# A change to a kernel

A Trainium2 kernel in raw Bass. Each change is traced through the code before it is run; then its result is given, and at the end why.

## The inputs

From the reference program:

~~~python
D_MODEL = 1024
BATCH = 1
SEQ = 256
DEPTH = 1
DEC_BATCH = 8
DEC_SEQ = 4
PAST_LEN = 2048
PAGE_SIZE = 128
GDN_HEADS = 8
GDN_DK = 128
GDN_DV = 128
GDN_CONV = 4
GDN_CHUNK = 64
QK_W = GDN_HEADS * GDN_DK
V_W = GDN_HEADS * GDN_DV
QKV_W = 2 * QK_W + V_W
CONF_DIM = D_MODEL
CONF_WIDTH = 31
MEM_LEN = 256
XA_HEADS = 4
XA_DH = D_MODEL // XA_HEADS
N_EXPERTS = 32
TOP_K = 4
D_FF = D_MODEL
SWIGLU_ALPHA = 1.702
SWIGLU_LIMIT = 7.0
SPLITS = (QKV_W, QKV_W + V_W, QKV_W + V_W + GDN_HEADS, QKV_W + V_W + 2 * GDN_HEADS,
          QKV_W + V_W + 2 * GDN_HEADS + 2 * CONF_DIM)
N_IN = SPLITS[-1] + 2 * D_MODEL
kernel_name = "hybrid_gdn_conformer_memxattn_moe_step"
~~~

The reference program's inputs, by name, type and shape:

~~~text
x_prompt: float32 [1, 256, 1024]
x_sample: float32 [8, 4, 1024]
mem_prompt: float32 [1, 256, 1024]
state_gdn: float32 [1, 8, 8, 128, 128]
state_gdn_conv: float32 [1, 8, 3, 3072]
state_conf_conv: float32 [1, 8, 30, 1024]
cache_mem_k: float32 [1, 8, 256, 4, 256]
cache_mem_v: float32 [1, 8, 256, 4, 256]
norm_mix: float32 [1, 1024]
w_in: float32 [1, 1024, 8208]
gdn_conv_w: float32 [1, 4, 3072]
gdn_a_log: float32 [1, 8]
gdn_dt_bias: float32 [1, 8]
gdn_norm: float32 [1, 128]
gdn_o: float32 [1, 1024, 1024]
conf_conv_w: float32 [1, 31, 1024]
conf_conv_b: float32 [1, 1024]
conf_ln_g: float32 [1, 1024]
conf_ln_b: float32 [1, 1024]
conf_pw2: float32 [1, 1024, 1024]
conf_pw2_b: float32 [1, 1024]
w_out: float32 [1, 1024, 1024]
norm_xa: float32 [1, 1024]
norm_mem: float32 [1, 1024]
xa_q: float32 [1, 1024, 1024]
xa_kv: float32 [1, 1024, 2048]
xa_o: float32 [1, 1024, 1024]
norm_ffn: float32 [1, 1024]
router_w: float32 [1, 1024, 32]
router_b: float32 [1, 32]
moe_w1: float32 [1, 32, 1024, 2048]
moe_b1: float32 [1, 32, 2048]
moe_w2: float32 [1, 32, 1024, 1024]
moe_b2: float32 [1, 32, 1024]
norm_final: float32 [1024]
~~~

## The kernel

This version passes the check below. Parts that the changes do not touch are left out, as marked.

~~~python
from contextlib import ExitStack
import concourse.bass as bass
from concourse import mybir
F32 = mybir.dt.float32
I32 = mybir.dt.int32
BF16 = mybir.dt.bfloat16
ALU = mybir.AluOpType
ACT = mybir.ActivationFunctionType
AX = mybir.AxisListType.X
P = 128
D = 1024
KC = D // P
SEQ, NB, DT = 256, 8, 4
NS = NB * DT
T = SEQ + NS
TT = (T + P - 1) // P
TROWS = [P, P, NS]
H = 8
GC = 4
QC = 3 * H
GM = GC - 1
GLEN = GM + SEQ + NB * (GM + DT)
CW = 31
CM = CW - 1
CLEN = CM + SEQ + NB * (CM + DT)
ML = 256
XH, XC = 4, 2
E, TOPK = 32, 4
FC = D // P
CAP = 64
LEVELS = 7
RING = 12
PCOL = 256
EPI = 12
def build(nc, d):
    with ExitStack() as ctx:
        def sb(name, shape, dt=F32):
            return ctx.enter_context(nc.sbuf_tensor(name, shape, dt))
        def sem(name):
            return ctx.enter_context(nc.semaphore(name))
        bank = [ctx.enter_context(nc.psum_tensor(f"bank{i}", [P, 512], F32)) for i in range(8)]
# ... lines 42 to 49 left out
        NPT = 10
# ... lines 51 to 54 left out
        w_router = sb("w_router", [P, KC, E])
        ring = sb("ring", [P, RING, 2048])
        xT = sb("xT", [P, KC, T])
        hT = sb("hT", [P, KC, T])
        arena = sb("arena", [P, 19200])
        SC = sb("SC", [P, 3, T])
        sg = sb("sg", [P, 2, T])
        rounds = sb("rounds", [1, 2, E], I32)
        A_QKV, A_Z = 0, QC * GLEN
        A_CV = A_Z + KC * T
        A_SA = A_CV + KC * CLEN
        A_SB = A_SA + KC * T
        assert A_SB + KC * T <= 19200
        def at(off, *shape):
            n = 1
            for s in shape:
                n *= s
            v = arena[:, off:off + n]
            if len(shape) == 2:
                return v.rearrange("p (a b) -> p a b", a=shape[0])
            if len(shape) == 3:
                return v.rearrange("p (a b c) -> p a b c", a=shape[0], b=shape[1])
            return v
# ... lines 78 to 87 left out
        VEC = {}
# ... lines 89 to 93 left out
        def vec(name, k):
            return prm[:, VEC[name] + k:VEC[name] + k + 1]
        def gdn_w(j, c):
            return prm[:, GW + QC * j + c:GW + QC * j + c + 1]
        def conf_w(j, c):
            r = KC * j + c
            r = r if r < 124 else r + 4
            return prm[:, CWO + r:CWO + r + 1]
        def cols(w, j):
            return w[0].rearrange("(k p) n -> p k n", p=P)[:, :, PCOL * j:PCOL * (j + 1)]
        def cols_at(w, c0):
            return w[0].rearrange("(k p) n -> p k n", p=P)[:, :, c0:c0 + PCOL]
        NQKV, NV = QC * P, H * P
        C_Z, C_A = NQKV, NQKV + NV
        C_GLU = C_A + 2 * H
        C_GATE = C_GLU + 2 * D
        W = d["w_in"]
# ... lines 111 to 124 left out
        PRE = len(pieces)
        def dense(n):
            return ring[:, n % RING, :].rearrange("p (k n) -> p k n", k=KC)
        def wide(n):
            return ring[:, n % RING, :].rearrange("p (k n) -> p k n", k=2)
        w_here = [sem(f"w_here{i}") for i in range(RING)]
        w_free = sem("w_free")
# ... lines 132 to 152 left out
        p_made, pg_made, xg_done, xg_evac, gate_made, sigm_made = [
            sem(n) for n in ["p_made", "pg_made", "xg_done", "xg_evac", "gate_made", "sigm_made"]]
        act_made, ysb_made, yt_done, ytok_evac, cg_done, cg_evac = [
            sem(n) for n in ["act_made", "ysb_made", "yt_done", "ytok_evac", "cg_done", "cg_evac"]]
        scat_done, scat_add, ex_self, ex_pe, ex_dve, ex_actv = [
            sem(n) for n in ["scat_done", "scat_add", "ex_self", "ex_pe", "ex_dve", "ex_actv"]]
        lo_made, hi_made, gates_made, gates_T_done, gates_T_made, b2_done = [
            sem(n) for n in ["lo_made", "hi_made", "gates_made", "gates_T_done", "gates_T_made", "b2_done"]]
        b2_added, ld_b2, xlo_evac, yhi_evac, ylo_made, cgl_made = [
            sem(n) for n in ["b2_added", "ld_b2", "xlo_evac", "yhi_evac", "ylo_made", "cgl_made"]]
        tr_free = [sem(f"tr_free{i}") for i in range(2)]
        proj_free = [sem(f"proj_free{i}") for i in range(4)]
        def chain(eng, s):
            n = {}
            def link(ins, signal=None, value=None):
                to = s if signal is None else signal
                n[to.name] = n.get(to.name, 0) + 1
                ins.then_inc(to, 1)
                eng.wait_ge(to, n[to.name] if value is None else value)
            return link
        in_jobs = []
# ... lines 174 to 178 left out
        PAR_ROWS = [73, 96, 124, 124] + [128] * 6
# ... lines 180 to 197 left out
        N_IN_JOBS = len(in_jobs)
        N_CONF_JOBS, N_GDN_JOBS = 2, 6
        def view(b, rows, n, shape):
            v = bank[b][0:rows, 0:n]
            if shape is None:
                return v
            if len(shape) == 2:
                return v.rearrange("p (a b) -> p a b", a=shape[0])
            return v.rearrange("p (a b c) -> p a b c", a=shape[0], b=shape[1])
        J_GLU, J_QKV, J_Z, J_GATE, J_PW2, J_O, J_OUT, J_KV, J_XQ, J_XO = 0, 16, 40, 48, 64, 72, 80, 88, 96, 104
        NP_GLU, NP_QKV, NP_Z, NP_GATE, NP_PW2, NP_O, NP_OUT = 0, 8, 20, 24, 32, 36, 40
        NP_KV, NP_XQ, NP_CACHE, NP_XO = 44, 52, 56, 72
        def job_ready(eng, j):
            eng.wait_ge(proj_done, j + 1)
        def job_left(eng, j):
            eng.wait_ge(proj_free[j % 4], j // 4 + 1)
        def proj_bank(j):
            return bank[j % 4][:, 0:T]
        def s4(ap):
            return ap.rearrange("p (b s) -> p b s", s=DT)
        def conf_new(c):
            return conf_hist[:, c, :, CM:CM + DT]
        hflat = hT[:, :, :].rearrange("p k t -> p (k t)")
        w3 = TT * P
        G = {}
# ... lines 223 to 239 left out
        def small3(i):
            return small[:, i:i + 24].rearrange("p (t n) -> p t n", t=TT)
# ... lines 242 to 255 left out
        def half(off, *shape):
            n = 1
            for x in shape:
                n *= x
            v = arena[:, off:off + (n + 1) // 2].bitcast(BF16)[:, 0:n]
            if len(shape) == 2:
                return v.rearrange("p (a b) -> p a b", a=shape[0])
            return v
        tok_hi, tok_lo = half(0, TT, D), half(1536, TT, D)
        logits, gates_, chosen, ties, run_a, run_b, place = [at(3072 + 96 * i, TT, E) for i in range(7)]
        top = at(3744, TT, 8)
        need = at(3768, 3)
        rounds_f = at(3776, 4, E)[0:1]
        ex_off = at(3904, E)
        ex_place = at(3936, TT)
        xg_hi, xg_lo = half(4096, KC, CAP), half(4352, KC, CAP)
        gate_, lin_, sig_ = at(4608, 512), at(5120, 512), at(5632, 512)
        act_ = at(6144, FC, CAP)
        y_hi, y_lo = half(6656, D)[0:CAP], half(7168, D)[0:CAP]
        cg_hi, cg_lo = half(7680, T)[0:CAP], half(7824, T)[0:CAP]
        onehot, pg = half(7968, TT, CAP), at(8064, TT, CAP)
        ex_xg_hi, ex_xg_lo = half(8256, KC, CAP), half(8512, KC, CAP)
        ex_act = at(8768, FC, CAP)
        ex_y_hi, ex_y_lo = half(9280, D)[0:CAP], half(9792, D)[0:CAP]
        ex_cg_hi, ex_cg_lo = half(10304, T)[0:CAP], half(10448, T)[0:CAP]
        ex_onehot, ex_pg = half(10592, TT, CAP), at(10688, TT, CAP)
# ... lines 282 to 289 left out
        XPE = {"gather": 1, "hidden": 2, "gates": 3, "output": 4, "scatter": 5}
        XDVE = {"onehot": 4, "xg": 9, "gate": 11, "act": 15, "cg": 16, "y": 18, "add": 19}
        XACT = {"xg": 1, "sig": 2, "cg": 3, "y": 4}
        XP, XD, XA = 4 + KC, 18 + KC, 4
        def at_least(eng, s, v):
            if not isinstance(v, int) or v > 0:
                eng.wait_ge(s, v)
        def w_slot(i):
            return (PRE + i) % RING
        def w_count(i):
            return 16 * ((PRE + i) // RING + 1)
        def high(ap):
            n = ap.shape[-1]
            return ap.bitcast(BF16)[:, 1:2 * n:2]
        def flat3(ap):
            return ap.rearrange("p k n -> p (k n)")
        def load_rounds(eng, e):
            return (eng.value_load(rounds[0:1, 0, bass.ds(e, 1)], min_val=0, max_val=(T - 1) // CAP),
                    eng.value_load(rounds[0:1, 1, bass.ds(e, 1)], min_val=0, max_val=E * (T - 1) // CAP))
        def bank_rows(eng, n, rows):
            eng.wait_ge(tr_done, n + 1)
            return bank[4 + n % 2][0:rows, :]
        PE_STEPS = (["rows", "turned"] + [f"{s}{l}" for l in range(1, LEVELS) for s in ("y", "z")]
                    + ["w", "vn0", "s1", "vn1", "sample", "vnt", "out"])
        DVE_STEPS = (["spread", "decay_in", "decayed", "xt0", "columns"] + [f"x{l}" for l in range(1, LEVELS)]
                     + ["qg", "vn0", "vn1", "vnT", "vn_s", "wide", "head"])
        ACT_STEPS = (["eg", "exp", "x0"] + [f"y{l}" for l in range(1, LEVELS)]
                     + ["nwt", "s1", "ws"])
        def step(eng, s, steps, h, name):
            eng.wait_ge(s, len(steps) * h + steps.index(name) + 1)
        tile_cols = [slice(0, P), slice(P, 2 * P), slice(2 * P, T)]
        def piece_read(n):
            if n >= NP_XO:
                return proj_done, J_XO + 2 * (n - NP_XO) + 2
            if n >= NP_CACHE + NB:
                return v_used, n - NP_CACHE - NB + 1
            if n >= NP_CACHE:
                return tr_done, 38 + 4 * (n - NP_CACHE + 1)
            if n >= NP_XQ:
                return proj_done, J_XQ + 2 * (n - NP_XQ) + 2
            if n >= NP_KV:
                return proj_done, J_KV + (n - NP_KV) + 1
            return proj_done, 2 * n + 2
        block = ctx.enter_context(nc.Block())
        @block.sync
        def _(sp):
            for n, src in enumerate(pieces):
                if n >= RING:
                    sp.wait_ge(*piece_read(n - RING))
                dst = ring[:, n % RING, :]
                sp.dma_start(dst.rearrange("p (k n) -> p k n", k=src.shape[1]), src).then_inc(w_here[n % RING], 16)
            w1 = d["moe_w1"][0].rearrange("e (k p) n -> p e k n", p=P)
            w2 = d["moe_w2"][0].rearrange("e (k p) n -> p e k n", p=P)
            def expert_in(e, ready):
                for i in range(EPI):
                    ready(i)
                    dst = ring[:, (PRE + i) % RING, :]
                    if i < KC:
                        sp.dma_start(dst, w1[:, e, i, :]).then_inc(w_here[(PRE + i) % RING], 16)
                    else:
                        f = 2 * (i - KC)
                        sp.dma_start(dst.rearrange("p (k n) -> p k n", k=2),
                                     w2[:, e, f:f + 2, :]).then_inc(w_here[(PRE + i) % RING], 16)
            expert_in(0, lambda i: sp.wait_ge(*piece_read(PRE + i - RING)))
            with sp.Fori(1, E) as e:
                expert_in(e, lambda i: sp.wait_ge(w_free, e * EPI - EPI + (i + 1)))
        @block.gpsimd
        def _(pool):
# ... lines 358 to 410 left out
            def load_states(h):
                pool.dma_start(states, d["state_gdn"][0, :, h].rearrange("b k v -> k b v")).then_inc(ld_state, 16)
# ... lines 413 to 430 left out
        def _(pe):
            mm, tp = nc.tensor.matmul, nc.tensor.transpose
            tr = [0]
            def turn(srcs, rows=None, step_=None):
                n = tr[0]
                tr[0] += 1
                if n >= 2:
                    pe.wait_ge(tr_free[n % 2], n // 2)
                c = 0
                for src, r in srcs:
                    m_ = src.shape[1]
                    last = tp(bank[4 + n % 2][0:m_, c:c + r], src, ident[0:r, 0:r])
                    c += r
                last.then_inc(tr_done, 1)
            sq = [0]
            def sum_squares(b, n=KC, cols_=T, lag=0):
                for k in range(n):
                    pe.wait_ge(sq_made, sq[0] + 1)
                    mm(bank[b][:, 0:cols_], ones[:, :], SC[:, sq[0] % 2, 0:cols_],
                       start=(k == 0), stop=(k == n - 1)).then_inc(sq_used, 1)
                    sq[0] += 1
            def piece(n):
                pe.wait_ge(w_here[n % RING], 16 * (n // RING + 1))
            def project(job, n0, pieces_, rhs):
                for p_ in range(pieces_):
                    piece(n0 + p_)
                    w = dense(n0 + p_)
                    for half in range(2):
                        j = job + 2 * p_ + half
                        if j >= 4:
                            job_left(pe, j - 4)
                        for k in range(KC):
                            last = mm(proj_bank(j), w[:, k, P * half:P * (half + 1)], rhs(k),
                                      start=(k == 0), stop=(k == KC - 1))
                        last.then_inc(proj_done, 1)
# ... lines 466 to 504 left out
            def l2_sums(n0, count):
                for n in range(n0, n0 + count):
                    if n >= 2:
                        pe.wait_ge(l2_read, n - 1)
                    sum_squares(4 + n % 2, 1)
# ... lines 510 to 515 left out
            def tiles(b, lhsT, rhs, n=TT, small=True):
                for t in range(n):
                    r = P if t < 2 or not small else NS
                    last = mm(bank[b][0:r, P * t:P * t + r], lhsT(t), rhs(t), start=True, stop=True)
                return last
            for h in range(H):
                D_ = lambda name: step(pe, g_dve, DVE_STEPS, h, name)
                A_ = lambda name: step(pe, g_act, ACT_STEPS, h, name)
# ... lines 524 to 621 left out
            def scores(u):
                h, t = u // 2, u % 2
                if u >= 2:
                    pe.wait_ge(xo_made, u - 1)
                for c in range(XC):
                    last = mm(bank[4 + u % 2][:, 0:ML], xq[:, XC * h + c, P * t:P * (t + 1)],
                              mem_kT[:, XC * h + c, :], start=(c == 0), stop=(c == XC - 1))
                last.then_inc(scores_done, 1)
# ... lines 630 to 644 left out
            NU = 2 * XH
# ... lines 646 to 714 left out
            def w_wait(e, i):
                pe.wait_ge(w_here[w_slot(i)], e * 16 + w_count(i))
            pe.wait_ge(gates_T_made, 1)
            pe.wait_ge(ld_b2, 16)
            for c in range(KC):
                if c >= 2:
                    pe.wait_ge(b2_added, c - 1)
                mm(bank[4 + c % 2][:, 0:T], b2_rows[:, P * c:P * (c + 1)], gates_T, start=True, stop=True).then_inc(b2_done, 1)
            def gather(hot, signal):
                for b, part in ((0, tok_hi), (3, tok_lo)):
                    for k in range(KC):
                        for t in range(TT):
                            r = TROWS[t]
                            last = mm(bank[b][:, CAP * k:CAP * (k + 1)], part[0:r, t, P * k:P * (k + 1)], hot[0:r, t, :],
                                      start=(k == 0 and t == 0), stop=(k == KC - 1 and t == TT - 1),
                                      skip_group_check=True)
                last.then_inc(signal, 1)
            def hidden(hi, lo, e, signal):
                for k in range(KC):
                    w_wait(e, k)
                    pe.wait_ge(lo_made, e * KC + (k + 1))
                    for f in range(2 * FC):
                        out = bank[1 + f // FC][:, CAP * (f % FC):CAP * (f % FC + 1)]
                        w_hi = high(ring[:, w_slot(k), P * f:P * (f + 1)])
                        mm(out, w_hi, hi[:, k, :], start=(k == 0 and f % FC == 0), stop=False, skip_group_check=True)
                        mm(out, w_hi, lo[:, k, :], start=False, stop=False, skip_group_check=True)
                        last = mm(out, w_lo[k][:, P * f:P * (f + 1)], hi[:, k, :], start=False,
                                  stop=(k == KC - 1 and f % FC == FC - 1), skip_group_check=True)
                    if signal is w_free or k == KC - 1:
                        last.then_inc(signal, 1)
            def output(a, e, signal):
                for i in range(4):
                    w_wait(e, KC + i)
                    for f in range(2 * i, 2 * i + 2):
                        for n in range(2):
                            o = 1024 * (f % 2) + 512 * n
                            last = mm(bank[6 + n][0:CAP, :], a[:, f, :], ring[:, w_slot(KC + i), o:o + 512],
                                      start=(f == 0), stop=(f == FC - 1))
                    if signal is w_free or i == 3:
                        last.then_inc(signal, 1)
            def turn_gates(pg_, signal):
                for t in range(TT):
                    r = TROWS[t]
                    last = (tp if t else mm)(bank[5][0:CAP, P * t:P * t + r], pg_[0:r, t, :], ident[0:r, 0:r])
                last.then_inc(signal, 1)
            def scatter(c, y, g_, signal):
                out = bank[4 + c % 2][:, 0:T]
                f_ = slice(P * c, P * (c + 1))
                mm(out, y[0][:, f_], g_[0], start=True, stop=False)
                mm(out, y[0][:, f_], g_[1], start=False, stop=False)
                mm(out, y[1][:, f_], g_[0], start=False, stop=True).then_inc(signal, 1)
            def extra(e, first):
                n, r0 = load_rounds(pe, e)
                with pe.If(n > 0):
                    with pe.Fori(0, n) as j:
                        r = pe.snap(r0 + j)
                        pe.wait_ge(xg_evac, e + 1)
                        pe.wait_ge(xlo_evac, e + 1)
                        if not first:
                            at_least(pe, scat_add, e * 8 - 8)
                            pe.wait_ge(ylo_made, e)
                        pe.wait_ge(ex_dve, r * XD + XDVE["onehot"])
                        gather(ex_onehot, ex_pe)
                        pe.wait_ge(ex_dve, r * XD + XDVE["xg"])
                        pe.wait_ge(ex_actv, r * XA + XACT["xg"])
                        hidden(ex_xg_hi, ex_xg_lo, e, ex_pe)
                        turn_gates(ex_pg, ex_pe)
                        pe.wait_ge(ex_dve, r * XD + XDVE["act"])
                        output(ex_act, e, ex_pe)
                        pe.wait_ge(ex_dve, r * XD + XDVE["y"])
                        for c in range(KC):
                            if c >= 2:
                                pe.wait_ge(ex_dve, r * XD + XDVE["add"] + c - 2)
                            scatter(c, (ex_y_hi, ex_y_lo), (ex_cg_hi, ex_cg_lo), ex_pe)
                        pe.wait_ge(ex_dve, r * XD + XD)
            def scatter_last(e):
                pe.wait_ge(cgl_made, e)
                pe.wait_ge(ylo_made, e)
                for c in range(KC):
                    if c >= 2:
                        pe.wait_ge(scat_add, e * 8 - 8 + (c - 1))
                    scatter(c, (y_hi, y_lo), (cg_hi, cg_lo), scat_done)
            def gates_last(e):
                pe.wait_ge(pg_made, e)
                at_least(pe, scat_add, e * 8 - 8)
                turn_gates(pg, cg_done)
            def expert(e, first, last_one):
                pe.wait_ge(xg_evac, e + 1)
                pe.wait_ge(xlo_evac, e + 1)
                hidden(xg_hi, xg_lo, e, w_free)
                if not first:
                    gates_last(e)
                if not last_one:
                    pe.wait_ge(p_made, e + 2)
                    gather(onehot, xg_done)
                if not first:
                    scatter_last(e)
                pe.wait_ge(act_made, e + 1)
                output(act_, e, w_free)
            pe.wait_ge(rounds_made, 1)
            pe.wait_ge(b2_added, KC)
            pe.wait_ge(p_made, 1)
            gather(onehot, xg_done)
            for e in (0, 1):
                extra(e, e == 0)
                expert(e, e == 0, False)
            with pe.Fori(2, E - 1) as e:
                extra(e, False)
# ... lines 823 to 833 left out
        def _(act):
            own = chain(act, act_self)
            A = nc.scalar.activation
            sq, root = [0], [0]
            def squares(src, n=KC, cols_=T):
                for k in range(n):
                    if sq[0] >= 2:
                        act.wait_ge(sq_used, sq[0] - 1)
                    A(SC[:, sq[0] % 2, 0:cols_], src(k), ACT.Square).then_inc(sq_made, 1)
                    sq[0] += 1
            def take_root(cols_=T):
                root[0] += 1
                act.wait_ge(root_in, root[0])
                A(SC[:, 2, 0:cols_], SC[:, 2, 0:cols_], ACT.Sqrt).then_inc(root_made, 1)
            def sigmoid(n, src, **kw):
                if n >= 2:
                    act.wait_ge(*sg_reader[n - 2])
                A(sg[:, n % 2, :], src, ACT.Sigmoid, **kw).then_inc(sig_made, 1)
            def read_bank(n, dst, shape, rows=P, w=512):
                act.wait_ge(tr_done, n + 1)
                A(dst, view(4 + n % 2, rows, w, shape), ACT.Copy).then_inc(tr_free[n % 2], 1)
            act.dma_start(st_x[:, 0:2, :], d["x_prompt"][0].rearrange("(t p) n -> p t n", p=P)).then_inc(ld_x, 16)
            act.dma_start(st_x[0:NS, 2, :], d["x_sample"].rearrange("b s n -> (b s) n")).then_inc(ld_x, 16)
# ... lines 857 to 887 left out
            def q_raw(c):
                j = J_QKV + c
                job_ready(act, j)
                if c == 0:
                    act.wait_ge(pads_made, 2)
                    act.wait_ge(tr_free[0], 11)
                A(qkv[:, c, GM:GM + SEQ], proj_bank(j)[:, 0:SEQ], ACT.Copy)
                A(gdn_hist[:, c, :, GM:GM + DT], s4(proj_bank(j)[:, SEQ:T]), ACT.Copy).then_inc(proj_free[j % 4], 1)
            for c in range(4):
                q_raw(c)
            for i in range(2):
                own(A(conf_rows[0:CM + NS, 512 * i:512 * i + 512], bank_rows(act, N_IN_JOBS + i, CM + NS), ACT.Copy),
                    tr_free[(N_IN_JOBS + i) % 2], (N_IN_JOBS + i) // 2 + 1)
            act.dma_start(d["out_conf_p"][0, 0], conf_rows[0:CM, :]).then_inc(st_conf_rows, 16)
# ... lines 902 to 937 left out
            def l2(n0, count, src):
                for n in range(n0, n0 + count + 1):
                    if n < n0 + count:
                        if n >= 2 * H:
                            pass
                        squares(lambda k: src(n), 1)
                    if n > n0:
                        act.wait_ge(l2_read, n)
                        A(sg[:, (n - 1) % 2, :], sg[:, (n - 1) % 2, :], ACT.Sqrt).then_inc(l2_root, 1)
# ... lines 947 to 949 left out
            for h in range(H):
                D_ = lambda name: step(act, g_dve, DVE_STEPS, h, name)
                P_ = lambda name: step(act, g_pe, PE_STEPS, h, name)
# ... lines 953 to 957 left out
                P_("turned")
                A(flat("x"), bank[6][:, 0:w3], ACT.Copy).then_inc(g_act, 1)
                for l in range(1, LEVELS):
                    n = w3 if l == 1 else 2 * P
                    P_(f"y{l}")
                    A(flat("y")[:, 0:n], bank[7][:, 0:n], ACT.Copy).then_inc(g_act, 1)
                P_("w")
                A(flat("nwt")[:, 0:T], bank[3][:, 0:T], ACT.Copy, scale=-1.0).then_inc(g_act, 1)
                P_("s1")
                A(s_one, bank[7][:, P:2 * P], ACT.Copy).then_inc(g_act, 1)
                P_("sample")
                A(w_q_s.rearrange("p b i s -> p (b i s)"), bank[4][:, 0:64], ACT.Copy).then_inc(g_act, 1)
            step(act, g_dve, DVE_STEPS, H - 1, "head")
            l2(2 * H, H, lambda n: qkv[:, n, 0:T])
# ... lines 972 to 981 left out
            for p_ in range(8):
                j = J_KV + p_
                job_ready(act, j)
                dst = (mem_k if p_ < 4 else mem_v)[:, :, PCOL * (p_ % 4):PCOL * (p_ % 4 + 1)]
                own(A(dst, bank[j % 4][:, :].rearrange("p (t n) -> p t n", t=2), ACT.Copy), proj_free[j % 4], j // 4 + 1)
                if p_ == 3:
                    act.dma_start(d["out_mem_k"][0, 0].rearrange("(t p) h e -> p t (h e)", p=P), mem_k[:, :, :]).then_inc(stores, 16)
# ... lines 989 to 992 left out
            for c in range(KC):
                j = J_XQ + c
                job_ready(act, j)
                A(xq[:, c, :], proj_bank(j), ACT.Copy).then_inc(proj_free[j % 4], 1)
            sc = XC ** -0.5 * P ** -0.5
            for u in range(2 * XH + 1):
# ... lines 999 to 1004 left out
                if u:
# ... lines 1006 to 1008 left out
                    A(xo[:, XC * h:XC * h + XC, P * t:P * (t + 1)],
                      bank[4 + v % 2][:, ML:2 * ML].rearrange("p (c n) -> p c n", c=XC), ACT.Copy).then_inc(xo_made, 1)
            for b in range(NB):
                for i in (1, 3):
# ... lines 1013 to 1016 left out
            act.wait_ge(s_scores, NB)
            A(probs[:, 0, :], bank[6][:, 0:ML], ACT.Copy).then_inc(sT_made, 1)
            u = 2 * XH
            act.wait_ge(max_made, u + 1)
# ... lines 1021 to 1023 left out
            act.wait_ge(v_used, NB)
            A(xo[:, :, SEQ:T], bank[5][:, 0:KC * NS].rearrange("p (c n) -> p c n", c=KC), ACT.Copy).then_inc(xo_made, 1)
            for j in range(J_XO + 4, J_XO + 8):
                job_left(act, j)
            squares(lambda k: xT[:, k, :])
            take_root()
            for i in (1, 3, 5):
                r = TROWS[i // 2]
                act.wait_ge(tr_done, 70 + i + 1)
                own(A(tok_hi[0:r, i // 2, 512:1024], bank[4 + i % 2][0:r, :], ACT.Copy), hi_made)
            act.wait_ge(max_made, 2 * XH + 2)
            own(A(gates_, gates_, ACT.Exp), exp_made)
            def extra(e, first):
                n, r0 = load_rounds(act, e)
                with act.If(n > 0):
                    with act.Fori(0, n) as j:
                        r = act.snap(r0 + j)
                        act.wait_ge(ex_pe, r * XP + XPE["gather"])
                        A(flat3(ex_xg_lo), bank[3][:, :], ACT.Copy).then_inc(ex_actv, 1)
                        act.wait_ge(ex_dve, r * XD + XDVE["gate"])
                        A(sig_, gate_, ACT.Sigmoid, scale=1.702).then_inc(ex_actv, 1)
                        act.wait_ge(ex_pe, r * XP + XPE["gates"])
                        A(ex_cg_hi, bank[5][0:CAP, 0:T], ACT.Copy).then_inc(ex_actv, 1)
                        act.wait_ge(ex_pe, r * XP + XPE["output"])
                        for i in range(2):
                            last = A(ex_y_hi[:, 512 * i:512 * i + 512], bank[6 + i][0:CAP, :], ACT.Copy)
                        last.then_inc(ex_actv, 1)
            def results(e):
                act.wait_ge(w_free, e * EPI)
                at_least(act, scat_done, e * 8 - 8)
                for i in range(2):
                    last = A(y_hi[:, 512 * i:512 * i + 512], bank[6 + i][0:CAP, :], ACT.Copy)
                last.then_inc(yhi_evac, 1)
            def gates_in(e):
                act.wait_ge(cg_done, e)
                A(cg_hi, bank[5][0:CAP, 0:T], ACT.Copy).then_inc(cg_evac, 1)
            def expert(e, first, last_one):
                if not first:
                    results(e)
                    gates_in(e)
                act.wait_ge(gate_made, e + 1)
                A(sig_, gate_, ACT.Sigmoid, scale=1.702).then_inc(sigm_made, 1)
                if not last_one:
                    act.wait_ge(xg_done, e + 2)
                    A(flat3(xg_lo), bank[3][:, :], ACT.Copy).then_inc(xlo_evac, 1)
            act.wait_ge(rounds_made, 1)
            act.wait_ge(xg_done, 1)
            A(flat3(xg_lo), bank[3][:, :], ACT.Copy).then_inc(xlo_evac, 1)
            for e in (0, 1):
                extra(e, e == 0)
                expert(e, e == 0, False)
            with act.Fori(2, E - 1) as e:
                extra(e, False)
                expert(e, False, False)
            extra(E - 1, False)
            expert(E - 1, False, True)
            results(E)
# ... lines 1081 to 1084 left out
            for i in (1, 3, 5):
                r = TROWS[i // 2]
                act.wait_ge(tr_done, 76 + i + 1)
                A(y_rows[0:r, i // 2, 512:1024], bank[4 + i % 2][0:r, :], ACT.Copy).then_inc(tr_free[1], 1)
            act.wait_ge(tr_free[0], 41)
            act.wait_ge(tr_free[1], 41)
# ... lines 1091 to 1097 left out
        def _(dve):
            own = chain(dve, dve_self)
            V = nc.vector
            tt, ts, stt, cp = V.tensor_tensor, V.tensor_scalar, V.scalar_tensor_tensor, V.tensor_copy
            sq, root, norm = [0], [0], [0]
            def norm_root(b, scale, eps, n=KC, cols_=T):
                sq[0] += n
                root[0] += 1
                dve.wait_ge(sq_used, sq[0])
                ts(SC[:, 2, 0:cols_], bank[b][:, 0:cols_], scale, eps, ALU.mult, ALU.add).then_inc(root_in, 1)
                dve.wait_ge(root_made, root[0])
                own(V.reciprocal(SC[:, 2, 0:cols_], SC[:, 2, 0:cols_]))
            def rms(src, gain, dst, b=6, cols_=T):
                norm_root(b, 1.0 / D, 1e-6, KC, cols_)
                norm[0] += 1
                for k in range(KC):
                    ins = stt(dst(k), src(k), vec(gain, k), SC[:, 2, 0:cols_], ALU.mult, ALU.mult)
                    own(ins, norm_made if k == KC - 1 else dve_self, norm[0] if k == KC - 1 else None)
            def read_bank(n, dst, shape, rows=P, w=512):
                dve.wait_ge(tr_done, n + 1)
                own(cp(dst, view(4 + n % 2, rows, w, shape)), tr_free[n % 2], n // 2 + 1)
# ... lines 1119 to 1152 left out
            def swish(c):
                dve.wait_ge(sig_made, 2 * KC + c + 1)
                own(tt(qkv[:, c, 0:T], bank[6 + c % 2][:, 0:T], sg[:, c % 2, :], ALU.mult), conv_made)
# ... lines 1156 to 1198 left out
            def l2(n0, count, finish, scale, eps):
                for n in range(n0, n0 + count + 1):
                    if n < n0 + count:
                        sq[0] += 1
                        dve.wait_ge(sq_used, sq[0])
                        a, b = (scale(n), eps(n))
                        own(ts(sg[:, n % 2, :], bank[4 + n % 2][:, 0:T], a, b, ALU.mult, ALU.add), l2_read)
                    if n > n0:
                        m = n - 1
                        dve.wait_ge(l2_root, n)
                        own(V.reciprocal(sg[:, m % 2, :], sg[:, m % 2, :]))
                        finish(m)
            def unit(m):
                own(tt(qkv[:, m, 0:T], qkv[:, m, 0:T], sg[:, m % 2, :], ALU.mult), unit_made)
# ... lines 1213 to 1217 left out
            def tile_rows(t):
                return slice(0, P if t < 2 else NS)
            for h in range(H):
                P_ = lambda name: step(dve, g_pe, PE_STEPS, h, name)
                A_ = lambda name: step(dve, g_act, ACT_STEPS, h, name)
# ... lines 1223 to 1277 left out
            def head_norm(m):
                h = m - 2 * H
                own(stt(qkv[:, m, 0:T], qkv[:, m, 0:T], vec("gdn_norm", 0), sg[:, m % 2, :], ALU.mult, ALU.mult))
                own(tt(qkv[:, m, 0:T], qkv[:, m, 0:T], zs[:, h, :], ALU.mult), o_made)
# ... lines 1282 to 1288 left out
            def residual(j0):
                for c in range(KC):
                    j = j0 + c
                    job_ready(dve, j)
                    own(tt(xT[:, c, :], xT[:, c, :], proj_bank(j), ALU.add), proj_free[j % 4], j // 4 + 1)
# ... lines 1294 to 1299 left out
            def row_max(u, b):
                own(V.tensor_reduce(stat[:, 32 + u:33 + u], bank[b][:, 0:ML], AX, ALU.max))
                own(ts(stat[:, u:u + 1], stat[:, 32 + u:33 + u], -sc, None, ALU.mult), max_made)
            def divide(u, p_):
                dve.wait_ge(exp_made, u + 1)
                own(V.reciprocal(stat[:, 16 + u:17 + u], stat[:, 16 + u:17 + u]))
                own(ts(probs[:, p_, :], probs[:, p_, :], stat[:, 16 + u:17 + u], None, ALU.mult), probs_made)
            NU = 2 * XH
# ... lines 1308 to 1330 left out
            for i in (0, 2, 4):
                r = TROWS[i // 2]
                dve.wait_ge(tr_done, 70 + i + 1)
                own(cp(tok_hi[0:r, i // 2, 0:512], bank[4 + i % 2][0:r, :]))
                own(tt(tok_lo[0:r, i // 2, 0:512], bank[4 + i % 2][0:r, :], tok_hi[0:r, i // 2, 0:512], ALU.subtract),
                    tr_free[0], (70 + i) // 2 + 1)
                dve.wait_ge(hi_made, i // 2 + 1)
                own(tt(tok_lo[0:r, i // 2, 512:D], bank[5][0:r, :], tok_hi[0:r, i // 2, 512:D], ALU.subtract),
                    tr_free[1], (70 + i) // 2 + 1)
            own(V.memset(logits, 0.0))
# ... lines 1341 to 1354 left out
            def running(a, b, n, rows):
                s = 1
                while s < n:
                    own(cp(b[rows, :, 0:s], a[rows, :, 0:s]))
                    own(tt(b[rows, :, s:n], a[rows, :, s:n], a[rows, :, 0:n - s], ALU.add))
                    a, b = b, a
                    s *= 2
                return a
# ... lines 1363 to 1365 left out
            own(tt(chosen, chosen, run, ALU.add), chosen_made)
            own(tt(gates_, logits, first_, ALU.subtract), max_made)
            dve.wait_ge(exp_made, NU + 2)
            own(tt(gates_, gates_, chosen, ALU.mult))
# ... lines 1370 to 1387 left out
            r_ = running(rounds_f[:, 1:2, :], rounds_f[:, 2:3, :], E, slice(0, 1))
            own(tt(rounds_f[:, 3:4, :], r_, rounds_f[:, 0:1, :], ALU.subtract))
            own(cp(rounds[:, 0, :], rounds_f[:, 0, :]))
            own(cp(rounds[:, 1, :], rounds_f[:, 3, :]), rounds_made)
# ... lines 1392 to 1394 left out
            def one_hot(dst, place_, t):
                r = TROWS[t]
                return ts(dst[0:r, t, :], slot_id[0:r, :], place_(t, r), None, ALU.is_equal)
            def gate_hot(dst, place_, e, t):
                r = TROWS[t]
                return ts(dst[0:r, t, :], slot_id[0:r, :], place_(t, r), gates_[0:r, t, bass.ds(e, 1)],
                          ALU.is_equal, ALU.mult)
            def bias1(e, lin):
                return prm[:, bass.ds(e * 16 + (B1O + 8 * lin), 8)].unsqueeze(2).to_broadcast((P, FC, CAP))
            def swiglu(e, link, first_sig, sig_wait, act_out, last_sig):
                hb = lambda i: bank[1 + i][:, :].rearrange("p (f n) -> p f n", f=FC)
                g3, l3 = gate_.rearrange("p (f n) -> p f n", f=FC), lin_.rearrange("p (f n) -> p f n", f=FC)
                link(tt(g3, hb(0), bias1(e, 0), ALU.add))
                link(ts(gate_, gate_, 7.0, None, ALU.min), first_sig)
                link(tt(l3, hb(1), bias1(e, 1), ALU.add))
                link(ts(lin_, lin_, 7.0, -7.0, ALU.min, ALU.max))
                link(stt(lin_, lin_, 1.0, gate_, ALU.add, ALU.mult))
                sig_wait()
                link(tt(act_out.rearrange("p f n -> p (f n)"), lin_, sig_, ALU.mult), last_sig)
            def low(e, k):
                w = ring[:, w_slot(k), :]
                dve.wait_ge(w_here[w_slot(k)], e * 16 + w_count(k))
                tt(w_lo[k], w, high(w), ALU.subtract).then_inc(lo_made, 1)
            def extra(e, first):
                n, r0 = load_rounds(dve, e)
                with dve.If(n > 0):
                    pc = lambda t, r: ex_place[0:r, t:t + 1]
                    c0 = [0]
                    with dve.Fori(0, n) as j:
                        r = dve.snap(r0 + j)
                        def link(ins, *_):
                            c0[0] += 1
                            ins.then_inc(ex_dve, 1)
                            dve.wait_ge(ex_dve, r * XD + c0[0])
                        link(ts(ex_place, place[:, :, bass.ds(e, 1)].rearrange("p t o -> p (t o)"),
                                ex_off[:, bass.ds(e, 1)], None, ALU.subtract))
                        for t in range(TT):
                            link(one_hot(ex_onehot, pc, t))
                        assert c0[0] == XDVE["onehot"]
                        for t in range(TT):
                            link(gate_hot(ex_pg, pc, e, t))
                        link(ts(ex_off[:, bass.ds(e, 1)], ex_off[:, bass.ds(e, 1)], float(CAP), None, ALU.add))
                        dve.wait_ge(ex_pe, r * XP + XPE["gather"])
                        link(cp(flat3(ex_xg_hi), bank[0][:, :]))
                        assert c0[0] == XDVE["xg"]
                        dve.wait_ge(ex_pe, r * XP + XPE["hidden"])
                        swiglu(e, link, None, lambda: dve.wait_ge(ex_actv, r * XA + XACT["sig"]), ex_act, None)
                        assert c0[0] == XDVE["act"] and XDVE["gate"] == XDVE["act"] - 4
                        dve.wait_ge(ex_actv, r * XA + XACT["cg"])
                        link(tt(ex_cg_lo, bank[5][0:CAP, 0:T], ex_cg_hi, ALU.subtract))
                        dve.wait_ge(ex_actv, r * XA + XACT["y"])
                        for i in range(2):
                            c_ = slice(512 * i, 512 * i + 512)
                            link(tt(ex_y_lo[:, c_], bank[6 + i][0:CAP, :], ex_y_hi[:, c_], ALU.subtract))
                        assert c0[0] == XDVE["y"]
                        for c in range(KC):
                            dve.wait_ge(ex_pe, r * XP + XPE["scatter"] + c)
                            link(tt(xT[:, c, :], xT[:, c, :], bank[4 + c % 2][:, 0:T], ALU.add))
                        assert c0[0] == XD
            N_E = 4
            def hot_gates(e):
                at_least(dve, cg_done, e - 1)
                for t in range(TT):
                    last = gate_hot(pg, lambda t, r: place[0:r, t, bass.ds(e - 1, 1)], e - 1, t)
                last.then_inc(pg_made, 1)
            def y_low(e):
                dve.wait_ge(yhi_evac, e)
                for i in range(2):
                    c_ = slice(512 * i, 512 * i + 512)
                    last = tt(y_lo[:, c_], bank[6 + i][0:CAP, :], y_hi[:, c_], ALU.subtract)
                last.then_inc(ylo_made, 1)
            def cg_low(e):
                dve.wait_ge(cg_evac, e)
                tt(cg_lo, bank[5][0:CAP, 0:T], cg_hi, ALU.subtract).then_inc(cgl_made, 1)
            def add_in(e):
                for c in range(KC):
                    dve.wait_ge(scat_done, e * 8 - 8 + (c + 1))
                    tt(xT[:, c, :], xT[:, c, :], bank[4 + c % 2][:, 0:T], ALU.add).then_inc(scat_add, 1)
            def expert(e, first, last_one, at_):
                n = [0]
                def link(ins, s=None, v=None):
                    if s is None:
                        n[0] += 1
                        ins.then_inc(ex_self, 1)
                        dve.wait_ge(ex_self, at_ + n[0])
                    else:
                        ins.then_inc(s, 1)
                        dve.wait_ge(s, v)
                if not first:
                    hot_gates(e)
                if not last_one:
                    dve.wait_ge(xg_done, e + 1)
                    for t in range(TT):
                        last = one_hot(onehot, lambda t, r: place[0:r, t, bass.ds(e + 1, 1)], t)
                    last.then_inc(p_made, 1)
                if not first:
                    y_low(e)
                dve.wait_ge(w_free, e * EPI + KC)
                def swi_link(ins, s=None):
                    link(ins, s, None if s is None else e + 1)
                swiglu(e, swi_link, gate_made, lambda: dve.wait_ge(sigm_made, e + 1), act_, act_made)
                if not first:
                    cg_low(e)
                if not last_one:
                    dve.wait_ge(xg_done, e + 2)
                    cp(flat3(xg_hi), bank[0][:, :]).then_inc(xg_evac, 1)
                if not first:
                    add_in(e)
                if not last_one:
                    for k in range(KC):
                        low(e + 1, k)
                assert n[0] == N_E, n[0]
            for t in range(TT):
                ins = one_hot(onehot, lambda t, r: place[0:r, t, 0:1], t)
                own(ins, p_made if t == 2 else dve_self)
            for k in range(KC):
                low(0, k)
            dve.wait_ge(xg_done, 1)
            own(cp(flat3(xg_hi), bank[0][:, :]), xg_evac)
            for e in (0, 1):
                extra(e, e == 0)
                expert(e, e == 0, False, e * N_E)
            with dve.Fori(2, E - 1) as e:
                extra(e, False)
                expert(e, False, False, e * N_E)
            extra(E - 1, False)
            expert(E - 1, False, True, (E - 1) * N_E)
            hot_gates(E)
# ... lines 1523 to 1530 left out
INS = ["x_prompt", "x_sample", "mem_prompt", "state_gdn", "state_gdn_conv", "state_conf_conv", "cache_mem_k",
# ... lines 1532 to 1535 left out
OUTS = [("y_p", (1, SEQ, D)), ("y_s", (NB, DT, D)), ("state_p", (1, 1, H, P, P)), ("gconv_p", (1, 1, GM, QC * P)),
        ("conf_p", (1, 1, CM, D)), ("mem_k", (1, 1, ML, XH, XC * P)), ("mem_v", (1, 1, ML, XH, XC * P)),
        ("state_s", (1, NB, H, P, P)), ("gconv_s", (1, NB, GM, QC * P)), ("conf_s", (1, NB, CM, D))]
def kernel(**inputs):
# ... lines 1540 to 1544 left out
    for name in INS:
        arrays[f"in_{name}"] = np.ascontiguousarray(inputs[name])
        d[name] = nc.dram_tensor(f"in_{name}", arrays[f"in_{name}"].shape, F32, kind="ExternalInput").ap()
    for name, shape in OUTS:
        d[f"out_{name}"] = nc.dram_tensor(f"out_{name}", shape, F32, kind="ExternalOutput").ap()
# ... lines 1550 to 1553 left out
~~~

## The check

Each version is built for the chip and then run in the instruction-level simulator with its race detector on. The run must end, and the outputs must be finite and agree with the reference within bounds. A version can fail by a data race, a semaphore race, a deadlock, NaN or inf, wrong values, a read of memory that it has not written, or a refusal by the build. The simulator fills memory that was never written with NaN and refuses most reads of bytes that still belong to an earlier tile.

## Change 1, to the kernel above

~~~diff
--- before.py
+++ after.py
@@ -27,7 +27,7 @@
 XH, XC = 4, 2
 E, TOPK = 32, 4
 FC = D // P
-CAP = 64
+CAP = 16
 LEVELS = 7
 RING = 12
 PCOL = 256
@@ -269,7 +269,7 @@
         ex_off = at(3904, E)
         ex_place = at(3936, TT)
         xg_hi, xg_lo = half(4096, KC, CAP), half(4352, KC, CAP)
-        gate_, lin_, sig_ = at(4608, 512), at(5120, 512), at(5632, 512)
+        gate_, lin_, sig_ = at(4608, FC * CAP), at(5120, FC * CAP), at(5632, FC * CAP)
         act_ = at(6144, FC, CAP)
         y_hi, y_lo = half(6656, D)[0:CAP], half(7168, D)[0:CAP]
         cg_hi, cg_lo = half(7680, T)[0:CAP], half(7824, T)[0:CAP]
@@ -1039,7 +1039,7 @@
                     with act.Fori(0, n) as j:
                         r = act.snap(r0 + j)
                         act.wait_ge(ex_pe, r * XP + XPE["gather"])
-                        A(flat3(ex_xg_lo), bank[3][:, :], ACT.Copy).then_inc(ex_actv, 1)
+                        A(flat3(ex_xg_lo), bank[3][:, 0:KC * CAP], ACT.Copy).then_inc(ex_actv, 1)
                         act.wait_ge(ex_dve, r * XD + XDVE["gate"])
                         A(sig_, gate_, ACT.Sigmoid, scale=1.702).then_inc(ex_actv, 1)
                         act.wait_ge(ex_pe, r * XP + XPE["gates"])
@@ -1065,10 +1065,10 @@
                 A(sig_, gate_, ACT.Sigmoid, scale=1.702).then_inc(sigm_made, 1)
                 if not last_one:
                     act.wait_ge(xg_done, e + 2)
-                    A(flat3(xg_lo), bank[3][:, :], ACT.Copy).then_inc(xlo_evac, 1)
+                    A(flat3(xg_lo), bank[3][:, 0:KC * CAP], ACT.Copy).then_inc(xlo_evac, 1)
             act.wait_ge(rounds_made, 1)
             act.wait_ge(xg_done, 1)
-            A(flat3(xg_lo), bank[3][:, :], ACT.Copy).then_inc(xlo_evac, 1)
+            A(flat3(xg_lo), bank[3][:, 0:KC * CAP], ACT.Copy).then_inc(xlo_evac, 1)
             for e in (0, 1):
                 extra(e, e == 0)
                 expert(e, e == 0, False)
@@ -1402,7 +1402,7 @@
             def bias1(e, lin):
                 return prm[:, bass.ds(e * 16 + (B1O + 8 * lin), 8)].unsqueeze(2).to_broadcast((P, FC, CAP))
             def swiglu(e, link, first_sig, sig_wait, act_out, last_sig):
-                hb = lambda i: bank[1 + i][:, :].rearrange("p (f n) -> p f n", f=FC)
+                hb = lambda i: bank[1 + i][:, 0:FC * CAP].rearrange("p (f n) -> p f n", f=FC)
                 g3, l3 = gate_.rearrange("p (f n) -> p f n", f=FC), lin_.rearrange("p (f n) -> p f n", f=FC)
                 link(tt(g3, hb(0), bias1(e, 0), ALU.add))
                 link(ts(gate_, gate_, 7.0, None, ALU.min), first_sig)
@@ -1435,7 +1435,7 @@
                             link(gate_hot(ex_pg, pc, e, t))
                         link(ts(ex_off[:, bass.ds(e, 1)], ex_off[:, bass.ds(e, 1)], float(CAP), None, ALU.add))
                         dve.wait_ge(ex_pe, r * XP + XPE["gather"])
-                        link(cp(flat3(ex_xg_hi), bank[0][:, :]))
+                        link(cp(flat3(ex_xg_hi), bank[0][:, 0:KC * CAP]))
                         assert c0[0] == XDVE["xg"]
                         dve.wait_ge(ex_pe, r * XP + XPE["hidden"])
                         swiglu(e, link, None, lambda: dve.wait_ge(ex_actv, r * XA + XACT["sig"]), ex_act, None)
@@ -1497,7 +1497,7 @@
                     cg_low(e)
                 if not last_one:
                     dve.wait_ge(xg_done, e + 2)
-                    cp(flat3(xg_hi), bank[0][:, :]).then_inc(xg_evac, 1)
+                    cp(flat3(xg_hi), bank[0][:, 0:KC * CAP]).then_inc(xg_evac, 1)
                 if not first:
                     add_in(e)
                 if not last_one:
@@ -1510,7 +1510,7 @@
             for k in range(KC):
                 low(0, k)
             dve.wait_ge(xg_done, 1)
-            own(cp(flat3(xg_hi), bank[0][:, :]), xg_evac)
+            own(cp(flat3(xg_hi), bank[0][:, 0:KC * CAP]), xg_evac)
             for e in (0, 1):
                 extra(e, e == 0)
                 expert(e, e == 0, False, e * N_E)
~~~

### Trace

**Step 1. The hunks.**
- `CAP = 64` becomes `CAP = 16`. This touches the expert views built from `half(...)` and `at(...)`, the columns `CAP * k` and `CAP * (f % FC)`, the rows `[0:CAP]`, and the two bounds in `load_rounds`. It also touches the left-out lines that fill `rounds_f`, `ex_off` and `slot_id`.
- `gate_, lin_, sig_` go from 512 to `FC * CAP` = 128 columns at the same offsets.
- Three ACT copies of `bank[3]` into `ex_xg_lo` or `xg_lo` (two of them `xg_lo`) read 0:128.
- `hb` in `swiglu` reads columns 0:128 of banks 1 and 2.
- Three DVE copies of `bank[0]` into `ex_xg_hi` or `xg_hi` read 0:128.
- No semaphore, wait or increment is edited.

**Step 2. Do the shapes agree?**
- `gather` writes `CAP * k : CAP * (k + 1)` for k = 0..7, so columns 0..127 of banks 0 and 3. The copies read 0:128 into `flat3` of an 8 × 16 view, which is 128 elements.
- `hidden` writes `bank[1 + f // FC]` at `CAP * (f % FC)`: f = 0 gives bank 1 columns 0..15, f = 7 gives 112..127, f = 15 gives bank 2 columns 112..127. `hb` reads 0:128 split by 8 into 16s, and `bias1` broadcasts to (128, 8, 16).
- `lin_` and `act_out` flatten to 128.

All widths match, and no unwritten PSUM column is read.

**Step 3. Are the views and PSUM accumulation still sound?** Every arena view keeps its offset and shrinks, so nothing overlaps anew. `half(4096, KC, CAP)` needs 64 words.

In `gather` and `hidden` only the first matmul of each bank has `start`. The Trainium skill (PSUM) states that a first matmul clears the written-bits of the whole bank over the quadrants it writes, and that later ones overwrite where the bit is clear. Columns 16..127 therefore begin by overwriting. `output` writes 16 rows of banks 6 and 7, all in quadrant 0, and the readers take `[0:CAP]`. Legal.

**Step 4. Does the smaller capacity change which code runs?** T is 256 + 32 = 288 tokens with `TOPK` = 4, so there are 1152 assignments over 32 experts, 36 on average. The first pass of every expert holds 16 slots, 512 in all. At least 640 assignments must go through `extra`.

Expert 0 can hold at most 288 assignments, of which 272 would be extra, so some expert e >= 1 must have extra rounds. At 64 slots the mean of 36 fits, and the loop could be skipped throughout.

The lines that compute `rounds` are left out. The bound `(T - 1) // CAP` = 17 and the addition of `float(CAP)` to `ex_off` per round show that n is meant as the count of further rounds of CAP. The body under `pe.If(n > 0)` must therefore be traced.

**Step 5. Counts inside one round.**
- DVE: `ex_place` 1, three `one_hot` to 4, three `gate_hot` to 7, `ex_off` 8, copy 9, six `swiglu` links to 15, `cg` 16, `y` 18, eight adds to 26. XD = 18 + 8 = 26.
- PE: gather 1, hidden 2, gates 3, output 4, eight scatters to 12. XP = 12.
- ACT: four, XA = 4.

The constants agree. The `gate` threshold 11 is the min on `gate_`, as the wait needs.

**Step 6. Expert 0's extra rounds.** `extra(0, True)` skips the `if not first` waits. PE waits `xg_evac` >= 1 and `xlo_evac` >= 1, both produced before `extra` by `own(cp(flat3(xg_hi), ...), xg_evac)` and the ACT copy.

PE then waits `ex_dve` >= 4 and gathers; DVE waits `ex_pe` >= 1; ACT copies bank 3; `hidden` waits on both copies. Scatter c = 1 reuses bank 5 after `ex_dve` >= 18, which follows `ex_cg_lo`'s read of bank 5 and, through `ex_actv`, ACT's read. Scatter c >= 2 waits for the add of c - 2.

PE ends the round at `r * XD + XD`. A second round finds every buffer released, so expert 0 completes.

**Step 7. Expert 0's main pass.** PE runs `hidden`, waits `p_made` >= 2, runs `gather`, then `output`. DVE raises `p_made` to 2, runs `swiglu`, copies bank 0 (`xg_evac` = 2), and makes `low(1, k)`. ACT copies bank 3 (`xlo_evac` = 2). With `first` true, DVE skips `y_low`, so `ylo_made` is still 0.

**Step 8. The extra rounds of an expert e >= 1, with e = 1 as the trip.** PE, inside the round:

`at_least(pe, scat_add, e * 8 - 8)` is 0, skipped; then `pe.wait_ge(ylo_made, e)`, so `ylo_made` >= 1.

Who increments it? Only `last.then_inc(ylo_made, 1)` in `y_low(e)`. `y_low(1)` is called in DVE's `expert(1, ...)` under `if not first`. DVE runs `extra(e, ...)` and only afterwards `expert(e, ...)`.

Can DVE leave `extra(1)` before PE moves? It links `ex_place`, the one-hots, the gates and `ex_off`, then meets `dve.wait_ge(ex_pe, r * XP + XPE["gather"])`. That increment comes from `gather(ex_onehot, ex_pe)`, which on PE stands after the wait on `ylo_made`. DVE waits for PE and PE waits for DVE.

**Step 9. Can ACT break the cycle?** `y_low(1)` also needs `yhi_evac` >= 1 from `results(1)`, in ACT's `expert(1)`, again after ACT's `extra(1)`. ACT's `extra(1)` starts with `act.wait_ge(ex_pe, r * XP + XPE["gather"])`. ACT is stuck on the same gather.

**Step 10. A middle trip and the last.** For e = 10, reaching `extra(10)` means DVE has run `y_low(1)` to `y_low(9)`, so `ylo_made` = 9, and PE asks for 10. For e = 31 it holds 30 and PE asks for 31. The count is always one short.

By contrast `scat_add` at e = 10 asks for 72, and nine calls of `add_in` have given 72, so that wait is met. Any e >= 1 with n > 0 stops, and step 4 shows there is at least one. Unseen lines could alter this only by also incrementing `ylo_made`; the printed order gives them no evident place to.

**Step 11. Remaining places.** The `value_load` bounds are 17 and 574; the true total of rounds stays under 1152 / 16 = 72. `turn_gates` writes `[0:16]` of bank 5 from `pg_[0:r, t, :]`, and `scatter` contracts over 16 rows. Both operands are in legal memory. The weight pieces still release through `w_free`, 12 per expert. If unseen lines kept a literal 64, values would be wrong instead, but nothing printed shows that.

**Step 12. Weighing.** The resized reads and views are consistent. The smaller CAP makes overflow rounds unavoidable, and for any expert after the first those rounds hold a closed cycle: PE on `ylo_made`, DVE and ACT on `ex_pe`. It does not depend on timing, and expert 0's rounds show no earlier fault. The forecast is that the run stops at the first expert e >= 1 with extra rounds.

Verdict before the run: it deadlocks (chance of passing: 4 in 100).

### Result

The version deadlocked.

~~~text
DeadlockException: Deadlock detected!
simulate(): machine quiescent with 7 timeline(s) still parked — deadlock:
  Core 0: PE waits for DVE, DVE waits for PE.
  The program has branches, so an instruction said to be still to come may never run.
  Core 0: PE is stuck at I-13670 (FusedRegOps, just before kernel.py:728): ylo_made (Sem206) is 0 and must be >= 1. DVE I-12902 (TensorTensor, kernel.py:1464) would add 1, but comes 58 instructions after I-12779, where DVE is stuck; 3 more instructions would add to it.
  Core 0: DVE is stuck at I-12779 (TensorCopy, kernel.py:1438): ex_pe (Sem193) is 24 and must be >= 25. PE I-4956 (Matmult, kernel.py:728) would add 1, but comes 48 instructions after I-13670, where PE is stuck; 35 more instructions would add to it.
  Core 0: SP is stuck at I-13652 (FusedRegOps, just before kernel.py:348): w_free (Sem112) is 12 and must be >= 13. PE I-5494 (Matmult, kernel.py:741) would add 1, but comes 548 instructions after I-13670, where PE is stuck; 35 more instructions would add to it.
  Core 0: PL is stuck at I-13649 (EventSemaphore, just after kernel.py:426): barrier_Pool_Activation_PE_DVE_SP_gather (Sem96) is 0 and must be >= 4. ACT I-13640 (Drain) would add 1, but comes 102 instructions after I-9192, where ACT is stuck; 3 more instructions would add to it.
  Core 0: ACT is stuck at I-9192 (Activation, kernel.py:1042): ex_pe (Sem193) is 24 and must be >= 25. PE I-4956 (Matmult, kernel.py:728) would add 1, but comes 48 instructions after I-13670, where PE is stuck; 35 more instructions would add to it.
~~~

## Trying a fix

Steps 8 and 9 found this: PE needs `ylo_made` >= 1 (0), while DVE and ACT need `ex_pe` >= 25 (24, two rounds of XP = 12). The wait protects unread banks 6 and 7, which the rounds' `output` writes, so this fix makes `results(e)` and `y_low(e)` precede the rounds; dropping the wait alone would lose results.

~~~diff
--- before.py
+++ after.py
@@ -1035,4 +1035,6 @@
             own(A(gates_, gates_, ACT.Exp), exp_made)
             def extra(e, first):
+                if not first:
+                    results(e)
                 n, r0 = load_rounds(act, e)
                 with act.If(n > 0):
@@ -1060,5 +1062,4 @@
             def expert(e, first, last_one):
                 if not first:
-                    results(e)
                     gates_in(e)
                 act.wait_ge(gate_made, e + 1)
@@ -1417,4 +1418,6 @@
                 tt(w_lo[k], w, high(w), ALU.subtract).then_inc(lo_made, 1)
             def extra(e, first):
+                if not first:
+                    y_low(e)
                 n, r0 = load_rounds(dve, e)
                 with dve.If(n > 0):
@@ -1488,6 +1491,4 @@
                         last = one_hot(onehot, lambda t, r: place[0:r, t, bass.ds(e + 1, 1)], t)
                     last.then_inc(p_made, 1)
-                if not first:
-                    y_low(e)
                 dve.wait_ge(w_free, e * EPI + KC)
                 def swi_link(ins, s=None):
~~~

`results(e)` needs only `w_free` and `scat_done` from PE's expert e - 1, and `y_low(e)` needs only `yhi_evac`, so `ylo_made` reaches e before any overflow gather. Each helper still runs once per expert, leaving every total unchanged, and `y_hi` and `y_lo` are separate from the `ex_` buffers. The main risk is a hidden fault in later overflow rounds or in left-out routing lines; expert 0's two completed rounds make that less likely. Chance of passing: 87 in 100.

The patched version passed the check.

The pass confirms that the patched order ends and gives accepted values, though it was not run on a chip. It cures the fault: banks 6 and 7 are drained before overflow work, and PE keeps its wait. DVE gives up an overlap: even without extra rounds, `hot_gates(e)` and the next `one_hot` calls now stand behind `y_low(e)`. Calling both helpers just before each `extra(e, ...)` whose `first` is false would do the same.

## Why change 1 failed

The rule comes from the code: a wait cannot be met by an increment that the incrementing engine issues only after waiting for something behind that wait. The wait on `ylo_made` also stands in the passing kernel. What likely protected it there was that no expert after the first had an extra round at 64 slots; the routing counts are not printed. A chip would hang too (not run).

The trace in hindsight. Step 8 decided it, with step 9 closing ACT's way out and step 4 proving that some rounds must occur. The result settles the doubt in step 4 about the left-out computation of `rounds`: expert 0 ran two extra rounds, and expert 1 entered its own. It also bears out step 6, since those two rounds completed. Step 10's caveat about unseen increments of `ylo_made` is answered by the message: the nearest one lies after DVE's stop. Step 11's remark on a literal 64 in left-out lines was untested by the failing run; the patched version's pass, with its accepted values, speaks against such a slip.

To carry over. When a capacity is cut so that a rarely taken overflow loop must run, trace each wait inside that loop to its increment. Check that the incrementing engine does not issue it only after its own pass through the same loop, where that pass waits for something that comes behind the wait.
